# A change to a kernel

A Trainium2 kernel in raw Bass. Each change is traced through the code before it is run; then its result is given, and at the end why.

## The inputs

From the reference program:

~~~python
D_MODEL = 1024
BATCH = 1
SEQ = 256
DEPTH = 2
D_FF = 2816
N_NORMS = 6
EPS = 1e-6
HEAD_DIM = 64
CONV_CH = 512
CONV_K = 31
SWA_HQ = 8
SWA_HKV = 2
SWA_G = SWA_HQ // SWA_HKV
WINDOW = 128
BLK = 128
FOX_H = 16
AB_IN = 2 * CONV_CH + SWA_HQ * HEAD_DIM + 2 * SWA_HKV * HEAD_DIM
AB_OUT = CONV_CH + SWA_HQ * HEAD_DIM
FOX_IN = 3 * FOX_H * HEAD_DIM + FOX_H
FOX_OUT = FOX_H * HEAD_DIM
NEG = -1e30
CHUNK = 64
N_A_LAYERS = DEPTH // 2
N_B_LAYERS = DEPTH - N_A_LAYERS
A_HEADS = 8
A_DQK = D_MODEL // 16
A_DV = D_MODEL // 8
A_QK = A_HEADS * A_DQK
A_V = A_HEADS * A_DV
A_IN = 2 * A_QK + 2 * A_V + 2 * A_HEADS
B_HEADS = 16
B_DH = D_MODEL // B_HEADS
B_DIM = B_HEADS * B_DH
LEFT_CHUNKS = 8
BAND = (LEFT_CHUNKS + 1) * CHUNK
MAX_REL = 256
N_REL = 2 * MAX_REL + 1
D_FF_2 = -(-8 * D_MODEL // (3 * 256)) * 256
NEG_INIT = -1e30
_drawn_inputs = setup_inputs
def setup_inputs(seed=0):
    out = dict(first_inputs(seed))
    for name, value in second_inputs(seed + 1).items():
        if name != "x":
            out[name + "_2"] = value
    return out
def setup_inputs(seed=0):
    import zlib
    import numpy as np
    out = dict(_drawn_inputs(seed))
    spreads = {}
    factors = {'a_g_head_2': 4.106, 'b_rel_bias_2': 8.0, 'kv_norm_g_2': 5.711}
    for name, (base, spread) in spreads.items():
        noise = np.random.default_rng([zlib.crc32(name.encode()), seed]).standard_normal(out[name].shape)
        drawn = base * np.exp(spread * noise) if base else spread * noise
        out[name] = __import__('jax').numpy.asarray(drawn.astype(out[name].dtype))
    for name, factor in factors.items():
        out[name] = (out[name] * factor).astype(out[name].dtype)
    return out
~~~

## The kernel

This version passes the check below. Parts that the changes do not touch are left out, as marked.

~~~python
import itertools
from contextlib import ExitStack
import concourse.bass as bass
from concourse import mybir
F32 = mybir.dt.float32
F32R = mybir.dt.float32r
BF16 = mybir.dt.bfloat16
ALU = mybir.AluOpType
ACT = mybir.ActivationFunctionType
AX_X = mybir.AxisListType.X
P = 128
S = 256
T = S // P
D = 1024
KB = D // P
FF = 2816
FC = 256
NC = FF // FC
PIECE = 2048
RING = 3
CH = 512
CB = CH // P
TAPS = 31
# ... lines 24 to 27 left out
TABLES = "natural_log_exp_and_others"
# ... lines 29 to 42 left out
O_BLOCK = {SWA: 4, FOX: 0, REL: 0}
# ... lines 44 to 48 left out
PHASES = 4
TURNS = 8
PE_CB = 3
def plan():
    steps, piece = [], 0
    def add(kind, n_pieces=0, **more):
        nonlocal piece
        steps.append(dict(kind=kind, piece=piece, n=n_pieces, **more))
        piece += n_pieces
    def ffn(index, pre_g, post_g, block):
# ... lines 59 to 83 left out
    ffn(4, ("norm_ffn_g_2", 0), None, 2)
# ... lines 85 to 87 left out
    ffn(5, ("norm_ffn_g_2", 1), None, 2)
# ... lines 89 to 91 left out
    for u, s in enumerate(x for x in steps if x.get("g") is not None):
        s["use"] = u
    for n, s in enumerate(x for x in steps if x["kind"] in ("pre", "again", "final")):
        s["at"] = n
    for n, s in enumerate(x for x in steps if x["kind"] in ("pre", "final")):
        s["stat"] = n
    for n, s in enumerate(x for x in steps if x["kind"] == "post"):
        s["at"] = n
    for n, s in enumerate(x for x in steps if x["kind"] == "post" and x["g"] is not None):
        s["at_normed"] = n
    for n, s in enumerate(x for x in steps if x["kind"] in ("ffn", "out")):
        s["y"] = n
    turns = 0
    for n, s in enumerate(steps):
        if s["kind"] in ("pre", "again") or (s["kind"] == "mix" and s["mixer"] == MLSTM):
            s["turn"] = turns
            turns += 1
        elif s["kind"] in ("ffn", "proj", "out"):
            s["after_turn"] = turns - 1
        if s["kind"] in ("pre", "final"):
            s["post"] = steps[n - 1] if n else None
# ... lines 113 to 119 stand in the diff
            s["first"] = True
            if s["mixer"] != SWA:
                steps[n - 1]["loads"] = s["mixer"]
        if s["kind"] == "post":
            s["y"] = steps[n - 1]["y"]
        if s["kind"] == "ffn":
            s["stat"] = steps[n - 1]["stat"]
    for r, s in enumerate([x for x in steps if x.get("defer")]):
        at = steps.index(s) + 1
        if s["to_ffn"]:
            steps[at]["r"] = r
            continue
        users = []
        while steps[at]["kind"] in ("proj", "again"):
            users.append(steps[at])
            at += 1
# ... lines 136 to 140 left out
    for n, s in enumerate(x for x in steps if x["kind"] == "proj" and x["n"]):
        s["slot"] = n
# ... lines 143 to 146 left out
def program(nc, A, out):
    steps, n_pieces = plan()
    gained = [s for s in steps if s.get("g") is not None]
    last_gain = {m: gained[max(u for u, s in enumerate(gained) if steps.index(s) < at)]
                 for m, at in ((s["mixer"], n) for n, s in enumerate(steps) if s["kind"] == "mix")}
    n_pre = sum(1 for s in steps if s["kind"] in ("pre", "again"))
    with ExitStack() as ctx:
        def sb(name, shape, dt=F32):
            return ctx.enter_context(nc.sbuf_tensor(name, shape, dt))
        def sem(name):
            return ctx.enter_context(nc.semaphore(name))
        raw = [sb(f"raw{i}", [P, PIECE]) for i in range(RING)]
        w_hi = [sb(f"w_hi{i}", [P, PIECE], F32R) for i in range(RING)]
        w_lo = [sb(f"w_lo{i}", [P, PIECE], F32R) for i in range(RING)]
# ... lines 161 to 164 left out
        xt_hi, xt_lo = xt[:, :, 0:S], xt[:, :, S:2 * S]
# ... lines 166 to 175 left out
        sg, hid = (shared[:, i * T * FC:(i + 1) * T * FC].rearrange("p (t n) -> p t n", t=T)
# ... lines 177 to 179 left out
        ht_hi = [sb(f"ht_hi{i}", [P, 2, S], F32R) for i in range(2)]
        ht_lo = [sb(f"ht_lo{i}", [P, 2, S], F32R) for i in range(2)]
        r_row = sb("r_row", [P, S])
# ... lines 183 to 247 left out
        ps = ctx.enter_context(nc.psum_tensor("ps", [P, 8, 512], F32))
# ... lines 249 to 252 left out
        GU_LAST, GU_LOOP = (4, 5), 4
# ... lines 254 to 257 left out
        hi_made = sem("hi_made")
        lo_made = sem("lo_made")
        piece_used = sem("piece_used")
# ... lines 261 to 280 left out
        xt_lo_made = sem("xt_lo_made")
        gu_tile0 = sem("gu_tile0")
        gu_copied = sem("gu_copied")
        gu_summed = sem("gu_summed")
        gate_scaled = sem("gate_scaled")
# ... lines 286 to 291 stand in the diff
        y_tile0 = sem("y_tile0")
        ht_turned = sem("ht_turned")
        ht_hi_made = sem("ht_hi_made")
        ht_lo_made = sem("ht_lo_made")
        gates_made = sem("gates_made")
# ... lines 297 to 355 left out
        def proj_source(s):
# ... lines 357 to 359 left out
            part, at = what[0], int(what[1])
# ... lines 361 to 391 left out
        Z_BANK, SUMS_BANK = 2, 7
# ... lines 393 to 406 left out
        def _(sp):
            def piece(p, pairs, more=0):
                slot = p % RING
                if p >= RING or not isinstance(more, int):
                    sp.wait_ge(lo_made, p - RING + 1 + more)
                for dst, src in pairs(raw[slot]):
                    sp.dma_start(dst, src).then_inc(raw_landed[slot], 16)
            def gate_up(wg, wu, c, half):
                def pairs(r):
                    v = r[:, :].rearrange("p (k n) -> p k n", k=4)
                    return [(v[:, :, 0:FC], rows(wg, half * 512, 4, c * FC, FC)),
                            (v[:, :, FC:2 * FC], rows(wu, half * 512, 4, c * FC, FC))]
                return pairs
# ... lines 420 to 484 left out
        def _(pool):
            def spread(v, n=P):
                return v.partition_broadcast(n)
            def gate_columns(m):
                pool.dma_start(zw[:, :, 0:16], rows(IN_W[m], 0, KB, IN_COL[m, "z"], 16)).then_inc(zw_landed, 16)
# ... lines 490 to 504 left out
            def gain_load(u):
                s = gained[u]
                if u > 2:
                    last = gained[u - 2]
                    if last["kind"] == "post":
                        pool.wait_ge(normed_y, 4 * (last["at_normed"] + 1))
                    else:
                        pool.wait_ge(xn_made, 4 * (last["at"] + 1))
                name, *at = s["g"]
                v = A[name]
                for i in at:
                    v = v[i]
                pool.dma_start(gain[u % 2][:, :], spread(v)).then_inc(gain_landed[u % 2], 16)
            def weigh(m):
                piece = [s["piece"] for s in steps if s["kind"] == "mix" and s["mixer"] == m][0] + 1
                raw_piece, hi_piece, lo_piece = (v[piece % RING] for v in (raw, w_hi, w_lo))
                for u in range(PAIRS[m]):
                    h, pr = 2 * (PAIR0[m] + u), prob[u % 3]
                    pool.wait_ge(rmass_made, RMASS0[m] + u + 1)
                    for q in range(T):
                        cols = slice(P * q, P * q + P * (q + 1))
# ... lines 526 to 529 left out
                    if 2 <= u < 6:
                        part = slice(512 * (u - 2), 512 * (u - 1))
                        pool.wait_ge(hi_made, piece + 1)
                        pool.wait_ge(lo_made, piece)
                        ins = nc.gpsimd.tensor_tensor(lo_piece[:, part], raw_piece[:, part],
# ... lines 535 to 540 stand in the diff
            select(upper[:, :], [[1, P]], 0, -1, 0.0, ALU.is_ge)
            const(nc.gpsimd.memset(ident_b[:, :], 0.0))
            select(ident_b[:, :], [[-1, P]], 0, 1, 1.0)
            const(nc.gpsimd.memset(causal_b[:, :], 0.0))
            select(causal_b[:, :].rearrange("p (g n) -> p g n", g=3)[:, 0:3:2, :], [[0, 2], [-1, P]], 0, 1, NEG, ALU.is_ge)
            for cols, base in ((slice(0, P), 0), (slice(P, 3 * P), P)):
# ... lines 547 to 574 left out
            for u, s in enumerate(gained):
                if u + 2 < len(gained):
                    ahead = gained[u + 2]
                    if ahead.get("loads") == MLSTM:
# ... lines 579 to 581 left out
                        pool.wait_ge(x_added, 4 * ahead["post"]["at"])
                        pool.dma_start(og_gain, spread(A["a_g_head_2"][0])).then_inc(og_landed, 16)
                    if ahead.get("loads") == REL:
                        pool.wait_ge(hs_made, T * HEADS[MLSTM])
                        table = A["b_rel_bias_2"]
                        pool.dma_start(mx[:, :, :], bass.AP(table.tensor, table.offset + MAX_REL_1 - (P - 1),
# ... lines 588 to 593 stand in the diff
                    if s is last_gain[REL]:
                        weigh(REL)
                    if s["kind"] == "pre" and s["to_swa"]:
                        for pad in (slice(0, TAPS - 1), slice(S + TAPS - PHASES, S + TAPS - 1)):
# ... lines 598 to 600 left out
                        for c in range(4):
                            for n in range(PHASES):
                                at = TAPS - 1 - n
                                pool.dma_start(a_phases[32 * n:32 * n + 32, :, c, at:at + S],
                                               a_late[32 * c:32 * c + 32, :, :]).then_inc(conv_spread, 16)
        @block.scalar
        def _(act):
# ... lines 608 to 615 left out
            def hi(p, more=0, more_landed=0):
                slot = p % RING
                act.wait_ge(raw_landed[slot], landed(p) + more_landed)
                if p >= RING or not isinstance(more, int):
                    act.wait_ge(piece_used, p - RING + 1 + more)
                nc.scalar.copy(w_hi[slot][:, :], raw[slot][:, :]).then_inc(hi_made, 1)
            hi_upto, hi_skip = next_splits(hi)
            def first_hi(k):
                part = slice(512 * k, 512 * (k + 1))
                act.wait_ge(first_landed[k], 32)
                nc.scalar.copy(w_hi[0][:, part], raw[0][:, part]).then_inc(first_hi_made if k < 3 else hi_made, 1)
# ... lines 627 to 631 left out
            def post_square(s, t):
# ... lines 633 to 636 left out
                else:
                    act.wait_ge(piece_used, s["piece"])
# ... lines 639 to 646 left out
            def pre_square(s, t):
                if s["post"]:
                    act.wait_ge(x_added, 4 * s["post"]["at"] + 2 * t + 2)
# ... lines 650 to 656 left out
            def turn(s, *groups):
                for g in groups:
                    t, half, bank = group_place(s, g)
                    if s["kind"] == "again":
                        act.wait_ge(piece_used, s["piece"] - 1 + half)
                    act.wait_ge(turned, 4 * s["turn"] + g + 1)
                    nc.scalar.copy(xt_hi[:, 4 * half:4 * half + 4, t * P:(t + 1) * P],
                                   ps[:, bank, :].rearrange("p (k n) -> p k n", k=4)).then_inc(xt_hi_made, 1)
            def norms(s):
                p, post = s["piece"], s["post"]
# ... lines 667 to 671 left out
                else:
# ... lines 673 to 691 left out
                    if s["to_ffn"]:
                        nc.scalar.preload_act_table_set(SILU_TABLES)
            def ffn(s):
                f, p = s["index"], s["piece"]
                def hidden_hi(src, dst):
                    nc.scalar.copy(dst[:, :, :], src).then_inc(ht_hi_made, 1)
                def chunk_(c, odd, more=0, more_landed=0, pieces=True, copy=False):
                    if copy:
                        act.wait_ge(piece_used, p + 4 + more)
                        nc.scalar.copy(gu_part, ps[:, GU_LOOP:GU_LOOP + 4, S:2 * S]).then_inc(gu_copied, 1)
                    act.wait_ge(gate_scaled, (NC - 1) * f + c)
                    nc.scalar.activation(sg[:, :, :], sg[:, :, :], ACT.Silu).then_inc(silu_made, 1)
                    if pieces:
                        hi(p + 6, more, more_landed)
                    act.wait_ge(hid_made, (NC + 1) * f + 2 + c)
                    hidden_hi(hid[:, :, :], ht_hi[odd])
                    if pieces:
                        hi(p + 7, more, more_landed)
                        hi(p + 8, more, more_landed)
                for t, used in enumerate(((gu_tile0, f + 1), (piece_used, p + 2))):
                    act.wait_ge(*used)
                    act.wait_ge(rstd_made, T * s["stat"] + t + 1)
                    nc.scalar.activation(sg[:, t, :], ps[:, GU_BANKS[0][t], 0:FC], ACT.Silu,
                                         scale=rstd[:, t:t + 1]).then_inc(silu_made, 1)
# ... lines 716 to 718 left out
                nc.scalar.copy(r_row[:, :], ps[:, R_BANK, 0:S]).then_inc(r_row_made, 1)
                act.wait_ge(ht_turned, f + 1)
                hidden_hi(ps[:, HT_BANK, :].rearrange("p (k n) -> p k n", k=2), ht_hi[0])
                hi(p + 5)
                chunk_(1, 1)
# ... lines 724 to 731 stand in the diff
            def proj(s):
                m, form, what, b0 = s["mixer"], s["form"], s["what"], half_of(s) if s["n"] else None
                last = s["piece"] + s["n"] - 1
                decays = DECAYS.get(what) if m == MLSTM else None
                if what == "o0":
                    nc.scalar.preload_act_table_set(SIGMOID_TABLES)
                after = steps[steps.index(s) + 1]
                if s["n"] == 2:
                    if after["kind"] == "again":
                        hi_upto(last + RING - 2)
                        turn(after, 0, 1)
                    hi_upto(last + (0 if what == EARLY.get(m) or decays and what == "v1" else
                                    1 if decays else RING - 1))
                    if after["kind"] == "again":
                        turn(after, 2, 3)
# ... lines 747 to 754 left out
                if s.get("spread"):
                    act.wait_ge(r_row_turned, s["r"] + 1)
                    nc.scalar.copy(r_row[:, :], ps[:, b0 + 2, 0:S]).then_inc(r_row_made, 1)
# ... lines 758 to 761 left out
                if s["n"]:
                    act.wait_ge(piece_used, last + 1)
                if s.get("first") and s.get("defer"):
                    act.wait_ge(rstd_made, T * (s["stat"] + 1))
                if form == "token":
                    at = 512 * int(what[1])
                    for t in range(T):
                        if what[0] == "v":
                            done = nc.scalar.mul(vt[:, t, at:at + 512], ps[:, b0 + t, :], rstd[:, t:t + 1])
                        else:
                            done = nc.scalar.activation(o_gate[:, t, at:at + 512], ps[:, b0 + t, :], ACT.Sigmoid,
                                                        scale=rstd[:, t:t + 1])
                elif form == "gates":
                    act.wait_ge(gates_made, GATES[m] + 1)
                    linked()
                    nc.scalar.copy(z_rows, ps[:, Z_BANK, 0:S]).then_inc(z_rows_made, 1)
                    hi_upto(last + RING)
                    act.wait_ge(gates_made, GATES[m] + 2)
                    for t in range(T):
                        done = nc.scalar.mul(z[:, t, :], ps[:, Z_BANK + 1, 16 * t:16 * t + 16], rstd[:, t:t + 1])
                elif form == "sums":
                    act.wait_ge(gates_made, GATES[m] + 3)
                    done = nc.scalar.copy(c_rows[:, :], ps[:, SUMS_BANK, 0:S])
                done.then_inc(proj_read, 1)
# ... lines 786 to 795 left out
            def proj_swa(s):
                what, b0, last = s["what"], half_of(s), s["piece"] + s["n"] - 1
                if s["form"] == "glu":
# ... lines 799 to 806 left out
                    else:
                        act.wait_ge(r_row_turned, s["r"] + 1)
                        nc.scalar.copy(r_row[:, :], ps[:, b0 + 2, 0:S]).then_inc(r_row_made, 1)
                        act.wait_ge(a_turned, 1)
                        nc.scalar.copy(a_late[:, 0, :], ps[:, 3, 0:S]).then_inc(a_late_made, 1)
                        hi_upto(last + RING - 1)
                    act.wait_ge(piece_used, last + 1)
# ... lines 814 to 822 left out
                elif what == "q0":
# ... lines 824 to 827 left out
                    act.wait_ge(piece_used, last + 1)
# ... lines 829 to 835 left out
                else:
                    act.wait_ge(piece_used, last + 1)
# ... lines 838 to 840 left out
            def probs(m, u):
# ... lines 842 to 853 left out
                for e in range(2):
                    for q in range(T):
# ... lines 856 to 858 left out
                        done = nc.scalar.activation(pr[:, e, cols], src, ACT.Exp,
                                                    bias=ntop[:, h + e, q:q + 1], **sums)
                done.then_inc(prob_made, 1)
            def turned_probs(m, u):
                act.wait_ge(prob_turned, PAIR0[m] + u + 1)
                nc.scalar.copy(prob_t[u % 2][:, :, :], ps[:, 4:6, 0:3 * P]).then_inc(prob_t_made, 1)
            def values_hi(m, u):
                act.wait_ge(o_made, PAIR0[m] + u + 1)
                nc.scalar.copy(xt_hi[:, O_BLOCK[m] + u, :], ps[:, o_bank(m, u), 0:S]).then_inc(o_hi_made, 1)
# ... lines 868 to 892 left out
            def mix_swa(s):
# ... lines 894 to 916 left out
                for g, two in enumerate(twos):
# ... lines 918 to 923 left out
                    nc.scalar.copy(xt_hi[:, two, :], a_sq[:, two, :]).then_inc(conv_hi, 1)
# ... lines 925 to 977 left out
        def _(dve):
# ... lines 979 to 986 left out
            def lo(p, more=0):
                slot = p % RING
                dve.wait_ge(hi_made, p + 1 + more)
                nc.vector.tensor_tensor(w_lo[slot][:, :], raw[slot][:, :], w_hi[slot][:, :].bitcast(F32),
                                        ALU.subtract).then_inc(lo_made, 1)
            lo_upto, lo_skip = next_splits(lo)
            def first_lo():
                for k in range(4):
                    part = slice(512 * k, 512 * (k + 1))
                    dve.wait_ge(*((first_hi_made, k + 1) if k < 3 else (hi_made, 1)))
                    ins = nc.vector.tensor_tensor(w_lo[0][:, part], raw[0][:, part], w_hi[0][:, part].bitcast(F32),
                                                  ALU.subtract)
                ins.then_inc(lo_made, 1)
# ... lines 1000 to 1004 left out
            def post_half(s, t, half):
                y, xh = ps[:, 2 * t + half, :], half_cols(x, t, half)
                if s["g"] is None:
                    if t == 0:
                        dve.wait_ge(y_tile0, s["y"] + 1)
                    else:
                        dve.wait_ge(piece_used, s["piece"])
# ... lines 1012 to 1020 left out
            def pre_half(s, t, half):
# ... lines 1022 to 1026 left out
                if s["kind"] != "again":
                    if s["post"]:
                        dve.wait_ge(x_added, 4 * s["post"]["at"] + 2 * t + half + 1)
# ... lines 1030 to 1045 left out
            def turn(s, *groups):
                for g in groups:
                    t, half, bank = group_place(s, g)
                    dve.wait_ge(xt_hi_made, 4 * s["turn"] + g + 1)
                    place = (slice(None), slice(4 * half, 4 * half + 4), slice(t * P, (t + 1) * P))
                    nc.vector.tensor_tensor(xt_lo[place], ps[:, bank, :].rearrange("p (k n) -> p k n", k=4),
                                            xt_hi[place].bitcast(F32), ALU.subtract).then_inc(xt_lo_made, 1)
            def norms(s):
                p, post = s["piece"], s["post"]
                if s["kind"] == "final":
                    for t in range(T):
                        post_tile(post, t)
# ... lines 1058 to 1060 left out
                def both(t, half):
                    if post:
                        post_half(post, t, half)
# ... lines 1064 to 1066 left out
                if post:
                    lo_upto(p)
                    turn(s, 0)
                else:
                    turn(s, 0)
                    first_lo()
                both(1, 0)
# ... lines 1074 to 1079 stand in the diff
                    for half in range(2):
                        for t in range(T):
                            pre_half(s["again"], t, half)
            def diagonals():
                for t in range(T):
                    ins = nc.vector.tensor_scalar(r_diag[:, t, :], ident[:, :], rstd[:, t:t + 1], None, ALU.mult)
                ins.then_inc(r_diag_made, 1)
            def ffn(s):
                f, p = s["index"], s["piece"]
                def hidden_lo(src, odd):
# ... lines 1090 to 1099 stand in the diff
                        dve.wait_ge(ht_lo_made, NC * f + c)
                        nc.vector.tensor_tensor(hid[:, :, :], wide(banks[1]), r_wide, ALU.mult)\
                            .then_inc(up_scaled, 1)
                    else:
                        summed = 2 * (NC - 3) * f + 2 * (c - 2)
                        dve.wait_ge(gu_copied, (NC - 3) * f + c - 1)
                        for n, dst in enumerate((sg, hid)):
                            if n == 1:
                                dve.wait_ge(ht_lo_made, NC * f + c)
                            two = slice(GU_LOOP + 2 * n, GU_LOOP + 2 * n + 2)
                            nc.vector.tensor_tensor(dst[:, :, :], ps[:, two, 0:S], gu_part[:, 2 * n:2 * n + 2, :],
                                                    ALU.add).then_inc(gu_summed, 1)
                        for n, (dst, scaled) in enumerate(((sg, gate_scaled), (hid, up_scaled))):
# ... lines 1113 to 1129 stand in the diff
                                                   scalar=rstd[:, t:t + 1], in1=sg[:, t, :],
                                                   op0=ALU.mult, op1=ALU.mult).then_inc(hid_made, 1)
                diagonals()
                lo(p + 3)
                lo(p + 4)
                dve.wait_ge(ht_hi_made, NC * f + 1)
                hidden_lo(ps[:, HT_BANK, :].rearrange("p (k n) -> p k n", k=2), 0)
                lo(p + 5)
                dve.wait_ge(r_row_made, s["r"] + 1)
                chunk_(1, 1, banks=GU_BANKS[1])
# ... lines 1140 to 1149 stand in the diff
                    if j >= 2:
                        dve.wait_ge(conv_made, j - 1)
                        ins = nc.vector.scalar_tensor_tensor(out=dst, in0=shifted, scalar=tap, in1=dst,
                                                             op0=ALU.mult, op1=ALU.add)
# ... lines 1154 to 1162 left out
            def proj_swa(s):
                what, b0, last = s["what"], half_of(s), s["piece"] + s["n"] - 1
                if s["form"] == "glu":
# ... lines 1166 to 1175 left out
                    for t in range(T):
                        ins = nc.vector.scalar_tensor_tensor(out=hid[:, t, :], in0=ps[:, b0 + t, 0:FC],
                                                             scalar=rstd[:, t:t + 1], in1=sg[:, t, :],
# ... lines 1179 to 1199 left out
                else:
                    dve.wait_ge(piece_used, last + 1)
                    nc.vector.tensor_tensor(kt[:, 0, :], ps[:, b0, 0:S], r_row[:, :], ALU.mult)\
                        .then_inc(proj_scaled, 1)
            def proj(s):
# ... lines 1205 to 1228 left out
                if s["scaled"]:
                    lo_upto(last + (1 if what == EARLY.get(m) or decays else RING - 1))
                    blocks, at = ps[:, half_of(s):half_of(s) + 4, 0:S], 4 * int(what[1])
                    dve.wait_ge(piece_used, last + 1)
# ... lines 1233 to 1241 left out
                if form == "gates":
# ... lines 1243 to 1272 left out
                    for sign in range(2):
                        for part in range(1, 3):
                            at = 24 * sign + 8 * part
# ... lines 1276 to 1301 left out
                if what in ("o0", "o1"):
                    dve.wait_ge(*evacuated(s["chunk"] + 1))
                    at = 512 * int(what[1])
# ... lines 1305 to 1345 left out
            def values_lo(m, u):
                dve.wait_ge(o_hi_made, O_PAIR0[m] + u + 1)
                kb = O_BLOCK[m] + u
                nc.vector.tensor_tensor(xt_lo[:, kb, :], ps[:, o_bank(m, u), 0:S], xt_hi[:, kb, :].bitcast(F32),
                                        ALU.subtract).then_inc(o_lo_made, 1)
# ... lines 1351 to 1360 left out
            def mix(s):
# ... lines 1362 to 1386 left out
                else:
                    values_lo(m, U - 2)
                    values_lo(m, U - 1)
                    dve.wait_ge(lo_made, p + 2)
# ... lines 1391 to 1415 left out
            def conv_block(b):
                dve.wait_ge(conv_summed, b + 1)
                at = CB - PE_CB + b
# ... lines 1419 to 1476 left out
            def conv_end():
                for g, two in enumerate(twos):
                    dve.wait_ge(conv_hi, g + 1)
                    nc.vector.tensor_tensor(xt_lo[:, two, :], a_sq[:, two, :], xt_hi[:, two, :].bitcast(F32),
                                            ALU.subtract).then_inc(conv_lo, 1)
# ... lines 1482 to 1496 left out
            for s in steps:
                k = s["kind"]
                if k in ("pre", "final"):
                    if k == "pre" and s["stat"] == 1:
# ... lines 1501 to 1505 left out
                elif k == "again":
                    lo_upto(s["piece"] + RING - 1)
                elif k == "ffn":
                    ffn(s)
# ... lines 1510 to 1518 left out
                elif k == "out":
                    lo_upto(s["piece"] + 4)
        @block.tensor
        def _(pe):
            def three(o, xh, xl, wh, wl, start, stop, stands="x"):
                for n, (a, b) in enumerate(((xh, wh), (xl, wh), (xh, wl))):
                    if stands == "w":
# ... lines 1526 to 1538 stand in the diff
            def x_blocks(kb, t):
                place = (slice(None), kb, slice(t * P, (t + 1) * P))
                return xt_hi[place], xt_lo[place]
            def turn(s, *groups):
                for g in groups:
                    t, half, bank = group_place(s, g)
                    if s["kind"] == "mix":
                        pe.wait_ge(hs_gated, g + 1)
                    else:
                        pe.wait_ge(xn_made, 4 * s["at"] + g + 1)
                    for k in range(4):
                        c0 = (4 * half + k) * P
                        ins = nc.tensor.transpose(ps[:, bank, k * P:(k + 1) * P], xn[:, t, c0:c0 + P],
                                                  ident[:, :])
                    ins.then_inc(turned, 1)
            def half_product(o, p, half, t, ends=(0, KB - 1), part=range(4)):
                w = [v[p % RING] for v in (w_hi, w_lo)]
                for k in part:
                    kb = 4 * half + k
                    cols = slice(512 * k, 512 * (k + 1))
                    ins = three(o, *x_blocks(kb, t), w[0][:, cols], w[1][:, cols], kb == ends[0], kb == ends[1])
# ... lines 1560 to 1579 left out
            def first_product(s, banks, tile0):
                p, pre = s["piece"], steps[steps.index(s) - 1]
# ... lines 1582 to 1589 left out
                for t in range(T):
                    pe.wait_ge(xt_hi_made, turn_at + 2 * t + 1)
                    pe.wait_ge(hi_made, p + 1)
# ... lines 1593 to 1598 left out
                    if t == 1:
                        ins.then_inc(piece_used, 1)
                    pe.wait_ge(xt_hi_made, turn_at + 2 * t + 2)
                    pe.wait_ge(hi_made, p + 2)
# ... lines 1603 to 1614 left out
                ins.then_inc(piece_used, 1)
# ... lines 1616 to 1621 left out
            def opening_product(s, banks):
                pre = steps[steps.index(s) - 1]
                def blocks(t, half, part, low=False, start=False, stop=False):
                    w = (w_lo if low else w_hi)[half]
                    for k in range(4):
                        if start:
                            pe.wait_ge(*((first_hi_made, k + 1) if k < 3 else (hi_made, 1)))
# ... lines 1629 to 1634 left out
                turn(pre, 1)
                pe.wait_ge(xt_lo_made, 1)
                blocks(0, 0, 1)
                split(0)
                blocks(0, 0, 0, low=True)
                turn(pre, 2)
                pe.wait_ge(xt_hi_made, 3)
                blocks(1, 0, 0, start=True)
                turn(pre, 3)
                blocks(1, 0, 0, low=True)
                pe.wait_ge(xt_lo_made, 3)
                blocks(1, 0, 1).then_inc(piece_used, 1)
                pe.wait_ge(hi_made, 2)
# ... lines 1648 to 1653 left out
                split(1)
                blocks(0, 1, 0, low=True, stop=True).then_inc(gu_tile0, 1)
                blocks(1, 1, 0, low=True, stop=True).then_inc(piece_used, 1)
            def rows_of_root(s, bank):
                pe.wait_ge(r_diag_made, s["r"] + 1)
                for t in range(T):
                    ins = nc.tensor.matmul(ps[:, bank, t * P:(t + 1) * P], ones[:, :], r_diag[:, t, :],
                                           start=True, stop=True)
# ... lines 1662 to 1667 stand in the diff
                        if banks:
                            split(q + half, more)
                        else:
                            pe.wait_ge(hi_made, q + half + 1 + more)
                        for k in range(4):
                            kb = 4 * half + k
                            col = [slice(512 * k + b * P, 512 * k + (b + 1) * P) for b in range(4)]
                            if banks:
                                ins = threes([(ps[:, banks[b // 2], (b % 2) * S:(b % 2 + 1) * S],
                                               xt_hi[:, kb, :], xt_lo[:, kb, :], w_hi[slot][:, col[b]],
                                               w_lo[slot][:, col[b]], (kb, b % 2) == (0, 0),
                                               (kb, b % 2) == (KB - 1, 1)) for b in (0, 2, 1, 3)], stands="w")
                                continue
                            for b in range(4):
                                nc.tensor.matmul(ps[:, GU_LOOP + b, :], w_hi[slot][:, col[b]], xt[:, kb, :],
                                                 start=kb == 0, stop=False)
                        if not banks:
                            split(q + half, more)
                            for k, b in itertools.product(range(4), range(4)):
                                kb = 4 * half + k
                                col = slice(512 * k + b * P, 512 * k + (b + 1) * P)
                                ins = nc.tensor.matmul(ps[:, GU_LOOP + b, 0:S], w_lo[slot][:, col], xt_hi[:, kb, :],
                                                       start=False, stop=kb == KB - 1)
# ... lines 1691 to 1702 stand in the diff
                    for k in range(2):
                        for t in range(T):
                            ins = down_block(q, k, t, odd, start)
                    ins.then_inc(piece_used, 1)
                def step(c, q, odd, more=0):
                    pe.wait_ge(up_scaled, (NC - 1) * f + c - 1)
                    gate_up(q, more)
                    down(c - 1, q + 2, 1 - odd, more)
                def rows_between():
                    pe.wait_ge(hid_made, (NC + 1) * f + T)
                    for k in range(2):
                        for t in range(T):
                            ins = nc.tensor.transpose(ps[:, HT_BANK, k * S + t * P:k * S + (t + 1) * P],
                                                      hid[:, t, k * P:(k + 1) * P], ident[:, :])
# ... lines 1717 to 1722 left out
                gate_up(p + 2, banks=GU_BANKS[1], between=rows_between)
                pe.wait_ge(r_row_made, s["r"] + 1)
                down(0, p + 4, 0, start=True)
                with pe.Fori(2, NC - 1, 2) as c:
                    step(c, p + 5, 0, 3 * (c - 2))
# ... lines 1728 to 1746 stand in the diff
                for t in range(T):
                    ins = nc.tensor.matmul(ps[:, Z_BANK + 1, 16 * t:16 * t + 16], z_rows[:, t * P:(t + 1) * P],
                                           by_32[:, 0:16], start=True, stop=True)
                ins.then_inc(gates_made, 1)
            def proj(s):
# ... lines 1752 to 1757 left out
                n = steps.index(s)
# ... lines 1759 to 1767 left out
                if form == "gates":
                    pe.wait_ge(consts_made, N_CONST)
                    pe.wait_ge(zw_landed, 32 * (1 + (m == MLSTM)))
                    for n, (first, xs) in enumerate(itertools.product((0, 4), (xt_hi, xt_lo))):
# ... lines 1772 to 1786 left out
                elif form == "both":
                    split(p)
                    slot = p % RING
# ... lines 1790 to 1797 left out
                    ins.then_inc(piece_used, 1)
                else:
                    if m == MLSTM and what in ("q0", "v1"):
                        pe.wait_ge(prob_made, PAIR0[m] + (1 if what == "q0" else 2))
                    for half in range(2):
                        slot = (p + half) % RING
# ... lines 1804 to 1807 left out
                        for two, k in ((two, k) for two in ((0, 2) if by_two else (0,)) for k in range(4)):
                            if two and k == 0:
                                pe.wait_ge(xt_lo_made, 4 * (s["after_turn"] + 1))
                            kb = 4 * half + k
# ... lines 1812 to 1823 left out
                        ins.then_inc(piece_used, 1)
# ... lines 1825 to 1844 left out
            def conv_block(b):
# ... lines 1846 to 1850 left out
                for q in range(TURNS):
                    for c in range(4):
                        at = PHASES * q
# ... lines 1854 to 1857 left out
            def mix_swa(s):
# ... lines 1859 to 1887 left out
                ins.then_inc(piece_used, 1)
# ... lines 1889 to 1902 left out
            def scores(m, u):
                n, kb = PAIR0[m] + u, 0 if m == SWA else u
# ... lines 1905 to 1968 left out
            def mix(s):
# ... lines 1970 to 1986 left out
                if m == MLSTM:
# ... lines 1988 to 1990 left out
                    pe.wait_ge(xt_lo_made, 4 * s["turn"] + 2)
# ... lines 1992 to 2002 left out
            def out_piece(s, n, tiles=range(T)):
# ... lines 2004 to 2007 left out
                if t == T - 1:
                    ins.then_inc(piece_used, 1)
            def out_(s):
# ... lines 2011 to 2018 left out
                pre = steps[steps.index(s) + 2]
                for t, n in ((0, 0), (0, 1), (1, 0), (1, 1)):
                    if t == 0:
                        split(q + n)
                    o, ends, early = ps[:, 2 * t + n, :], (None, 4 * half + 3), ()
                    if (t, n) == (1, 1) and pre.get("early"):
                        early = (0, 1)
# ... lines 2026 to 2028 left out
                    if t == 1:
                        ins.then_inc(piece_used, 1)
# ... lines 2031 to 2074 left out
~~~

## The check

Each version is built for the chip and then run in the instruction-level simulator with its race detector on. The run must end, and the outputs must be finite and agree with the reference within bounds. A version can fail by a data race, a semaphore race, a deadlock, NaN or inf, wrong values, a read of memory that it has not written, or a refusal by the build. The simulator fills memory that was never written with NaN and refuses most reads of bytes that still belong to an earlier tile.

## Change 1, to the kernel above

~~~diff
--- before.py
+++ after.py
@@ -113,7 +113,7 @@
             s["defer"] = s["kind"] == "pre"
             s["to_swa"] = s["kind"] == "pre" and steps[n + 1].get("mixer") == SWA
             s["to_ffn"] = s["kind"] == "pre" and steps[n + 1]["kind"] == "ffn"
-            s["early"] = s["to_ffn"] and bool(n) and steps[n - 1]["g"] is None
+            s["early"] = s["kind"] == "pre" and bool(n)
         if s["kind"] == "mix":
             s["out"] = steps[n + 1]
         if s["kind"] == "proj" and steps[n - 1]["kind"] == "pre":
@@ -286,6 +286,13 @@
         up_scaled = sem("up_scaled")
         silu_made = sem("silu_made")
         hid_made = sem("hid_made")
+        gu_first_half = sem("gu_first_half")
+        gate_first_half = sem("gate_first_half")
+        up_first_half = sem("up_first_half")
+        silu_first_half = sem("silu_first_half")
+        hid_first_half = sem("hid_first_half")
+        ht_hi_first_half = sem("ht_hi_first_half")
+        ht_lo_first_half = sem("ht_lo_first_half")
         r_diag_made = sem("r_diag_made")
         r_row_turned = sem("r_row_turned")
         r_row_made = sem("r_row_made")
@@ -535,6 +542,13 @@
                                                       hi_piece[:, part].bitcast(F32), ALU.subtract)
                         if u == 5:
                             ins.then_inc(lo_made, 1)
+            def first_lo_after(s):
+                p = s["piece"] + s["n"]
+                slot = p % RING
+                pool.wait_ge(hi_made, p + 1)
+                pool.wait_ge(lo_made, p)
+                nc.gpsimd.tensor_tensor(w_lo[slot][:, :], raw[slot][:, :], w_hi[slot][:, :].bitcast(F32),
+                                        ALU.subtract).then_inc(lo_made, 1)
             const(nc.gpsimd.memset(ones[:, :], 1.0))
             const(nc.gpsimd.memset(mean_w[:, :], 1.0 / CH))
             const(nc.gpsimd.memset(upper[:, :], 1.0))
@@ -588,6 +602,9 @@
                                                             [[1, P], [N_REL, 16], [1, S]])).then_inc(rel_landed, 16)
                         pool.wait_ge(rel_landed, 16)
                         nc.gpsimd.memset(mx[0:64, :, 0:64], NEG).then_inc(rel_masked, 1)
+                    done = steps[steps.index(s) - (2 if s["kind"] == "pre" and u and not s["post"]["g"] else 1)]
+                    if u and done["kind"] == "ffn":
+                        first_lo_after(done)
                     gain_load(u + 2)
                     if s is last_gain[FOX]:
                         weigh(FOX)
@@ -724,8 +741,14 @@
                 with act.Fori(2, NC - 1, 2) as c:
                     chunk_(c, 0, 3 * (c - 1), 32 * (c - 1), copy=True)
                     chunk_(c + 1, 1, 3 * c, 32 * c, copy=True)
-                chunk_(NC - 1, 0, pieces=False)
-                nc.scalar.preload_act_table_set(TABLES)
+                for k in range(2):
+                    act.wait_ge(*((gate_scaled, (NC - 1) * (f + 1)) if k else (gate_first_half, f + 1)))
+                    nc.scalar.activation(sg[:, k, :], sg[:, k, :], ACT.Silu)\
+                        .then_inc(silu_made if k else silu_first_half, 1)
+                    if k:
+                        nc.scalar.preload_act_table_set(TABLES)
+                    act.wait_ge(*((hid_made, (NC + 1) * (f + 1)) if k else (hid_first_half, f + 1)))
+                    nc.scalar.copy(ht_hi[0][:, k, :], hid[:, k, :]).then_inc(ht_hi_made if k else ht_hi_first_half, 1)
                 end = p + 3 * NC
                 hi_skip(end)
                 hi_upto(end)
@@ -1074,6 +1097,7 @@
                 turn(s, 1)
                 both(1, 1)
                 turn(s, 2, 3)
+                dve.wait_ge(lo_made, p + 1)
                 lo_upto(p + RING - 1)
                 if s.get("again"):
                     dve.wait_ge(turned, 4 * (s["turn"] + 1))
@@ -1090,10 +1114,9 @@
                     nc.vector.tensor_tensor(ht_lo[odd][:, :, :], src, ht_hi[odd][:, :, :].bitcast(F32),
                                             ALU.subtract).then_inc(ht_lo_made, 1)
                 r_wide = r_by(2)
-                def chunk_(c, odd, more=0, pieces=True, banks=None):
+                def chunk_(c, odd, more=0, banks=None):
                     wide = lambda bank: ps[:, bank, :].rearrange("p (k n) -> p k n", k=2)
-                    used = p + 4 + more if pieces else p + 3 * NC - 2
-                    dve.wait_ge(piece_used, used)
+                    dve.wait_ge(piece_used, p + 4 + more)
                     if banks:
                         nc.vector.tensor_tensor(sg[:, :, :], wide(banks[0]), r_wide, ALU.mult)\
                             .then_inc(gate_scaled, 1)
@@ -1113,17 +1136,29 @@
                             dve.wait_ge(gu_summed, summed + n + 1)
                             nc.vector.tensor_tensor(dst[:, :, :], dst[:, :, :], r_wide, ALU.mult)\
                                 .then_inc(scaled, 1)
-                    if pieces:
-                        lo(p + 6, more)
+                    lo(p + 6, more)
                     dve.wait_ge(silu_made, (NC + 1) * f + 2 + c)
                     dve.wait_ge(up_scaled, (NC - 1) * f + c)
                     nc.vector.tensor_tensor(hid[:, :, :], hid[:, :, :], sg[:, :, :], ALU.mult).then_inc(hid_made, 1)
-                    if pieces:
-                        lo(p + 7, more)
+                    lo(p + 7, more)
                     dve.wait_ge(ht_hi_made, NC * f + c + 1)
                     hidden_lo(hid[:, :, :], odd)
-                    if pieces:
-                        lo(p + 8, more)
+                    lo(p + 8, more)
+                def last_half(k):
+                    dve.wait_ge(*((piece_used, p + 3 * NC - 2) if k else (gu_first_half, f + 1)))
+                    nc.vector.tensor_tensor(sg[:, k, :], ps[:, GU_LAST[k], 0:S], r_row[:, :], ALU.mult)\
+                        .then_inc(gate_scaled if k else gate_first_half, 1)
+                    if k == 0:
+                        dve.wait_ge(ht_lo_made, NC * f + NC - 1)
+                    nc.vector.tensor_tensor(hid[:, k, :], ps[:, GU_LAST[k], S:2 * S], r_row[:, :], ALU.mult)\
+                        .then_inc(up_scaled if k else up_first_half, 1)
+                    dve.wait_ge(*((silu_made, (NC + 1) * (f + 1)) if k else (silu_first_half, f + 1)))
+                    dve.wait_ge(*((up_scaled, (NC - 1) * (f + 1)) if k else (up_first_half, f + 1)))
+                    nc.vector.tensor_tensor(hid[:, k, :], hid[:, k, :], sg[:, k, :], ALU.mult)\
+                        .then_inc(hid_made if k else hid_first_half, 1)
+                    dve.wait_ge(*((ht_hi_made, NC * (f + 1)) if k else (ht_hi_first_half, f + 1)))
+                    nc.vector.tensor_tensor(ht_lo[0][:, k, :], hid[:, k, :], ht_hi[0][:, k, :].bitcast(F32),
+                                            ALU.subtract).then_inc(ht_lo_made if k else ht_lo_first_half, 1)
                 for t in range(T):
                     dve.wait_ge(silu_made, (NC + 1) * f + t + 1)
                     nc.vector.scalar_tensor_tensor(out=hid[:, t, :], in0=ps[:, GU_BANKS[0][t], FC:2 * FC],
@@ -1140,10 +1175,9 @@
                 with dve.Fori(2, NC - 1, 2) as c:
                     chunk_(c, 0, 3 * (c - 1))
                     chunk_(c + 1, 1, 3 * c)
-                chunk_(NC - 1, 0, pieces=False, banks=GU_LAST)
-                end = p + 3 * NC
-                lo_skip(end)
-                lo_upto(end)
+                last_half(0)
+                last_half(1)
+                lo_skip(p + 3 * NC + 1)
             def taps(first, last):
                 for j in range(first, last):
                     dst, tap, shifted = (acc[:, 0, :], acc_odd)[j % 2], conv_cols[:, 0, j:j + 1], a_pad[:, j:j + S]
@@ -1526,13 +1560,16 @@
                         a, b = b, a
                     ins = nc.tensor.matmul(o, a, b, start=start and n == 0, stop=stop and n == 2)
                 return ins
-            def threes(group, stands="x"):
+            def threes(group, stands="x", between=None):
                 for n, (hi_lo_a, hi_lo_b) in enumerate(((0, 0), (1, 0), (0, 1))):
                     for o, xh, xl, wh, wl, start, stop in group:
                         a, b = (xh, xl)[hi_lo_a], (wh, wl)[hi_lo_b]
                         if stands == "w":
                             a, b = b, a
                         ins = nc.tensor.matmul(o, a, b, start=start and n == 0, stop=stop and n == 2)
+                        if n == 1 and between:
+                            between()
+                            between = None
                 return ins
             def split(p, more=0):
                 pe.wait_ge(lo_made, p + 1 + more)
@@ -1662,6 +1699,21 @@
                 ins.then_inc(r_row_turned, 1)
             def ffn(s):
                 f, p = s["index"], s["piece"]
+                def last_gate_up(q):
+                    for half in range(2):
+                        slot = (q + half) % RING
+                        split(q + half)
+                        for bs in ((0, 1, 2, 3),) if half == 0 else ((0, 2), (1, 3)):
+                            for k in range(4):
+                                kb = 4 * half + k
+                                col = [slice(512 * k + b * P, 512 * k + (b + 1) * P) for b in range(4)]
+                                ins = threes([(ps[:, GU_LAST[b % 2], (b // 2) * S:(b // 2 + 1) * S],
+                                               xt_hi[:, kb, :], xt_lo[:, kb, :], w_hi[slot][:, col[b]],
+                                               w_lo[slot][:, col[b]], (kb, b // 2) == (0, 0),
+                                               (kb, b // 2) == (KB - 1, 1)) for b in bs], stands="w")
+                            if bs == (0, 2):
+                                ins.then_inc(gu_first_half, 1)
+                        ins.then_inc(piece_used, 1)
                 def gate_up(q, more=0, banks=None, between=lambda: None):
                     for half in range(2):
                         slot = (q + half) % RING
@@ -1691,12 +1743,12 @@
                         ins.then_inc(piece_used, 1)
                         if half == 0:
                             between()
-                def down_block(q, k, t, odd, start=False, stop=False):
+                def down_block(q, k, t, odd, start=False, stop=False, between=None):
                     h = (slice(None), k, slice(t * P, (t + 1) * P))
                     col = [slice(k * D + n * 512, k * D + (n + 1) * 512) for n in range(2)]
                     return threes([(ps[:, 2 * t + n, :], ht_hi[odd][h], ht_lo[odd][h], w_hi[q % RING][:, col[n]],
                                     w_lo[q % RING][:, col[n]], start and k == 0, stop and k == 1)
-                                   for n in range(2)])
+                                   for n in range(2)], between=between)
                 def down(chunk, q, odd, more=0, start=False):
                     pe.wait_ge(ht_lo_made, f * NC + chunk + 1)
                     split(q, more)
@@ -1728,19 +1780,22 @@
                     step(c + 1, p + 5, 1, 3 * (c - 1))
                 q = p + 3 * NC - 2
                 pe.wait_ge(up_scaled, (NC - 1) * f + NC - 2)
-                gate_up(q - 2, banks=GU_LAST)
+                last_gate_up(q - 2)
                 pe.wait_ge(ht_lo_made, f * NC + NC - 1)
                 split(q)
                 down_block(q, 0, 0, 1)
                 down_block(q, 1, 0, 1)
-                down_block(q, 0, 1, 1)
-                pe.wait_ge(ht_lo_made, f * NC + NC)
+                pe.wait_ge(ht_lo_first_half, f + 1)
                 split(q + 1)
                 down_block(q + 1, 0, 0, 0)
+                pe.wait_ge(ht_lo_made, f * NC + NC)
                 down_block(q + 1, 1, 0, 0, stop=True).then_inc(y_tile0, 1)
+                down_block(q, 0, 1, 1)
                 down_block(q, 1, 1, 1).then_inc(piece_used, 1)
                 down_block(q + 1, 0, 1, 0)
-                down_block(q + 1, 1, 1, 0, stop=True).then_inc(piece_used, 1)
+                pre = steps[steps.index(s) + 2]
+                down_block(q + 1, 1, 1, 0, stop=True,
+                           between=(lambda: turn(pre, 0)) if pre["kind"] == "pre" else None).then_inc(piece_used, 1)
             def z_by_token(m):
                 pe.wait_ge(by_32_made, 1)
                 pe.wait_ge(z_rows_made, 1 + (m == MLSTM))
~~~

### Trace

1. Hunks in order.
- plan: `early` becomes true for every "pre" but the first.
- Seven new semaphores, `gu_first_half` to `ht_lo_first_half`.
- Pool: `first_lo_after` writes `w_lo[slot]` from `raw[slot]` and `w_hi[slot]` and increments `lo_made`. It is called in the gain loop before `gain_load(u + 2)`.
- ScalarE: the last chunk's SiLU and `ht_hi[0]` copy are split by k.
- VectorE: `norms` gains `dve.wait_ge(lo_made, p + 1)`; `chunk_` loses its no-pieces form; `last_half(k)` is new; `lo_skip(p + 3 * NC + 1)` replaces the skip and the lo.
- TensorE: `threes` and `down_block` get `between`; `last_gate_up` fills banks 4 and 5 by k; the final down blocks are reordered, with `turn(pre, 0)` inside the last.

2. Piece numbers, NC = 11. gate_up of chunk c >= 1 uses p+3c-1 and p+3c; down of chunk c uses p+3c+4 for c <= 9, and chunk 10 uses p+32. So q = p+31, and `last_gate_up(q - 2)` uses p+29 and p+30. Its two increments bring `piece_used` to p+31, which is `p + 3 * NC - 2` in `last_half(1)`. The numbers agree.

3. Layout of `last_gate_up`. Columns per k are gate b=0,1 then up b=2,3. `GU_LAST[b % 2]` at `(b // 2) * S` puts gate k and up k in one bank, k=0 in bank 4 and k=1 in bank 5. `last_half(k)` reads 0:S as gate and S:2S as up, which matches. Does one group wipe the other's bits? Start is set only for (kb, b//2) = (0, 0), n = 0: b=0 clears bank 4, b=1 clears bank 5, and b=2 and b=3 come later without start. The Trainium skill's PSUM page says a matmul without `first_mm` overwrites where the bit is clear, so both halves begin fresh. Stop is on b=2 and b=3, the last issued per bank.

4. Bank sharing. `gu_first_half` sits on the last matmul of (0, 2), after all of bank 4 is finished. The following (1, 3) matmuls write only bank 5, while VectorE reads bank 4. VectorE reads bank 5 only after `piece_used` p+31. Before this, TensorE waits `up_scaled` 10f+9, so chunk 9's readers of banks 4 to 7 are done. No collision.

5. Semaphore counts for f = 0. `gate_scaled` and `up_scaled`: chunks 1 to 9 give 9, `last_half(1)` gives 10 = (NC-1)(f+1). `silu_made`: 2 tiles, 9 chunks, 1 last = 12 = (NC+1)(f+1). `hid_made` likewise 12. `ht_hi_made` and `ht_lo_made`: 11. The first-half ones rise by 1 per ffn and are waited at f+1. Each has one incrementing instruction. Totals per ffn are unchanged, so the next ffn's waits hold.

6. Buffers of the halves. Does `sg[:, 0, :]` overwrite data chunk 9 still reads? VectorE has passed chunk 9's `ht_hi_made` wait, which follows `hid_made` and so the multiply's completion. `hid` waits `ht_lo_made` 11f+10, after chunk 9's readers. `ht_hi[0][:, 0, :]` was last read by down of chunk 8, which TensorE issued before `last_gate_up`; the chain `gu_first_half`, `gate_first_half`, silu, `hid_first_half` orders the copy after it. The multiply waits both its inputs; the subtraction waits ScalarE, which waited `hid`. Every same-engine read-after-write has a wait in between.

7. Cycles between the halves. ScalarE: silu 0, copy 0, silu 1, copy 1. VectorE: all of half 0, then half 1. Each wait points to an earlier instruction on the other queue. TensorE needs neither for (1, 3). The table reload follows the second SiLU, leaving only copies, and the Trainium skill's ScalarE page puts copy in every set. Closed.

8. Down order. `down_block(q + 1, 0, 0, 0)` reads k=0 of `ht_hi[0]` and `ht_lo[0]` after `ht_lo_first_half`; k=1 blocks follow `ht_lo_made` 11(f+1). Tile 0 adds into banks 0 and 1, tile 1 into 2 and 3, and `stop` is last in each. Piece p+31 is released after its last reader, then p+32. `piece_used` keeps its order.

9. `lo_made` from two engines. VectorE's loop ends at chunk 9 with `more` = 24, thus piece p+32; count p+33. Pool's piece is `s["piece"] + s["n"]` = p+33, and it waits `lo_made` p+33 and `hi_made` p+34. VectorE's `lo_skip` makes its next piece p+34, so `lo_upto(p)` in the next norm has nothing to do, and `dve.wait_ge(lo_made, p + 1)` stands before the next lo. Neither engine can pass the other. The slot: ScalarE's hi of p+33 waited `piece_used` p+31, so the reader of p+30 is gone. For other pres, VectorE made piece p itself or finds it made already.

10. Is Pool called once for each ffn that needs it? With a gained post, `steps.index(s) - 1` is the ffn; with an ungained one, the pre's index - 2 is. A pre after a gained post finds a post there and skips. The first pre has `u` = 0. The final step skips, with no next piece. The call lies under `u + 2 < len(gained)`; after ffn 4 comes a pre with another pre and the final after it, so it is included.

11. Can Pool be stuck before that call? The REL branch waits `hs_made` of MLSTM when `ahead` is REL's pre, two gains after MLSTM's pre; the ffn before MLSTM has its call one gain earlier if its post is gained. `gain_load` before the call waits on norms earlier than the ffn. `first_lo_after` precedes `gain_load(u + 2)`, whose gain is needed later. No cycle appears.

12. `between`. After n=1 of the first group, four transposes go into group 0's bank, then banks 2 and 3 resume. `turn(pre, 0)` waits `xn_made` 4*at+1. Does this need the unfinished tile 1? `y_tile0` has already been raised on a finished matmul. VectorE's printed order is `lo_upto(p)`, `turn(s, 0)`, `both(1, 0)`: group 0 comes before tile 1. In the ungained case tile 1's post waits `piece_used`, after the turn. For a gained post, `post_square` waits `piece_used` only in its `else`, the later tile. ScalarE's exact order in `norms` is left out; a square of tile 1 placed ahead of tile 0's post square would close a cycle, and no printed line puts it there.

13. Who omits the duplicate turn? `out_` tests `pre.get("early")`, and `first_product` fetches `pre`, but its lines 1582 to 1589 are left out, as are `group_place` and the use of `early = (0, 1)`. All pres after the first now have `early`, and both ffn and out serve them, so the flag is consistent across producers. xt is rewritten only after `turned`, which follows all gate_up reads on TensorE. Banks 4 and 5 were read before `ht_lo_made`, which TensorE already waited. Nothing printed contradicts it.

14. Weighing. Counts, banks and buffers of the half split close; the two-engine `lo_made` is chained. The riskiest new access is the early `turn(pre, 0)` inside the last down block, since it blocks TensorE before `piece_used`; the line that closes it as far as printed is `.then_inc(y_tile0, 1)` ahead of it, with VectorE's `turn(s, 0)` ahead of `both(1, 0)`. A hang there, through ScalarE's unseen order, is the remaining risk. The forecast is a pass.

Verdict before the run: it passes the check (chance of passing: 73 in 100).

### Result

The version passed the check.

## Why change 1 passed

A near version failed with a data race:

~~~text
RaceCondition: Single-core race (core 0)
READ(raw2) without proper synchronization with prior op WRITE(raw2) that updates raw_landed2 to 848, but this READ only waited on raw_landed2 >= 832. The prior op is SDMA packets on HWDGE queue of SP (qSPDynamicHW) engines 0,1,2,3,4,5,6,7,8,9,10,11,12,13,14,15 (#164 on engine 0).
Prior Instruction I-234 :  SP DMACopy wait:S[lo_made]>=78 out=[dt.float32@raw2_set:[[2048, 128], [512, 4], [1, 256]]] in=[dt.float32@in_ffn_w_gate_dram_set+7209216:[[2816, 128], [360448, 4], [1, 256]]] queue=qSPDynamicHW mode=Copy oob_is_err=True cce_op=AluOpType.bypass single_packet=False ant_dge_precooked=True  update:S[raw_landed2]+=16
[cut]
~~~

From that version to this one:

~~~diff
--- before.py
+++ after.py
@@ -603,8 +603,7 @@
                         pool.wait_ge(rel_landed, 16)
                         nc.gpsimd.memset(mx[0:64, :, 0:64], NEG).then_inc(rel_masked, 1)
-                    at = steps.index(s)
-                    over = [x for x in steps[at - 2:at] if x["kind"] == "ffn" and at > 2]
-                    if over:
-                        first_lo_after(over[-1])
+                    done = steps[steps.index(s) - (2 if s["kind"] == "pre" and u and not s["post"]["g"] else 1)]
+                    if u and done["kind"] == "ffn":
+                        first_lo_after(done)
                     gain_load(u + 2)
                     if s is last_gain[FOX]:
~~~

The easiest place to break is Pool's decision to split the next phase's first piece, since `first_lo_after` adds to `lo_made`, a count that also releases `raw` slots. It must run once per ffn that has a next phase. The deciding line is `done = steps[steps.index(s) - (2 if s["kind"] == "pre" and u and not s["post"]["g"] else 1)]`. A gained post finds its ffn one step back. The pre after that post looks one step back, finds the post and skips. A pre after an ungained post looks two back. `if u` excludes the first pre.

The near version searched `steps[at - 2:at]`. For a gained post beyond step 2 (`at > 2` drops an earlier one), both the post and the following pre find the same ffn, so the call runs twice.

The message fits. SP's write waits `S[lo_made]>=78`, which by `p - RING + 1` is piece 80, slot 2. Its source offset is 2·1024·2816 + 512·2816 + 256: weight index 2, second half, chunk 1, so `p + 3` = 80 and p = 77. Piece 77 also lies in slot 2. The first call splits it and raises `lo_made` to 78, which admits piece 80. The repeated call's waits, 77 on `lo_made` and 78 on `hi_made`, are already met, so it reads raw2 while SP rewrites it. The message does not name the reader; Pool's second subtraction is likely.

On a chip. No chip run of this version is shown, and a pass in the simulator leaves that open.

The trace in hindsight. The forecast was right. Step 10 decided it with "A pre after a gained post finds a post there and skips", the case the near version broke; step 9 supplied the handover of `lo_made` at p+33. The recounts hold: p+29 and p+30 for the last gate/up, p+32 for VectorE's last split, 12 for `silu_made` and `hid_made`, 11 for `ht_lo_made`. Steps 9 to 13 lean on left-out lines: `next_splits`, the plan's step order after ffn 4, whether the post before MLSTM has a gain, ScalarE's `norms`, and `first_product`. The pass settles, for the simulator, the doubts in steps 11 to 13 about a stuck Pool, ScalarE's order around the early `turn(pre, 0)` and a doubled turn.

To carry over. When a second engine takes over one split in a counted ring, list every step that triggers the call and confirm each piece is split and counted exactly once; a repeat can read a slot whose refill the first increment already released.
